# A change to a kernel

A Trainium2 kernel in Tile. Each change is traced through the code before it is run; then its result is given, and at the end why.

## The reference

~~~python
import jax, jax.numpy as jnp
from jax import lax
import numpy as np
D_MODEL = 2048
BATCH = 1
SEQ = 512
DEPTH = 2
CHUNK = 64
D_MIX = D_MODEL
D_GLA = D_MIX // 2
D_ATT = D_MIX - D_GLA
GLA_HEADS = 4
GLA_DK = D_GLA // 2 // GLA_HEADS
GLA_DV = D_GLA // GLA_HEADS
GLA_KW = GLA_HEADS * GLA_DK
GLA_GATE_RANK = 16
GLA_TAU = 16.0
ATT_HEADS = 8
ATT_HD = D_ATT // ATT_HEADS
LEFT_CHUNKS = 8
BAND = (LEFT_CHUNKS + 1) * CHUNK
REL_CLIP = 128
N_REL = 2 * REL_CLIP + 1
EPS = 1e-6
SPLIT_SIZES = (GLA_KW, GLA_KW, D_GLA, D_GLA, GLA_GATE_RANK, D_ATT, D_ATT, D_ATT, D_ATT)
D_IN = GLA_KW * 2 + D_GLA * 2 + GLA_GATE_RANK + D_ATT * 4
kernel_name = "hymba_gla_chunkattn_sandwich"
def rmsnorm(x, g):
    xf = x.astype(jnp.float32)
    y = xf * lax.rsqrt(jnp.mean(xf * xf, axis=-1, keepdims=True) + EPS) * g.astype(jnp.float32)
    return y.astype(x.dtype)
def split_columns(z):
    points = []
    acc = 0
    for s in SPLIT_SIZES[:-1]:
        acc += s
        points.append(acc)
    return jnp.split(z, points, axis=-1)
def gla_chunk_causal(q, k, v, log_a):
    out_dtype = v.dtype
    B, S, H, DK = q.shape
    DV = v.shape[-1]
    nc = S // CHUNK
    qf = q.astype(jnp.float32).reshape(B, nc, CHUNK, H, DK) * (DK ** -0.5)
    kf = k.astype(jnp.float32).reshape(B, nc, CHUNK, H, DK)
    vf = v.astype(jnp.float32).reshape(B, nc, CHUNK, H, DV)
    L = jnp.cumsum(log_a.astype(jnp.float32).reshape(B, nc, CHUNK, H, DK), axis=2)
    L_end = L[:, :, -1]
    k_dec = kf * jnp.exp(L_end[:, :, None] - L)
    U = jnp.einsum('bnchk,bnchv->bnhkv', k_dec, vf)
    A = jnp.exp(L_end)
    def step(state, inp):
        a, u = inp
        new = a[..., None] * state + u
        return new, new
    init = jnp.zeros((B, H, DK, DV), jnp.float32)
    _, states = lax.scan(step, init, (jnp.swapaxes(A, 0, 1), jnp.swapaxes(U, 0, 1)))
    states = jnp.swapaxes(states, 0, 1)
    o = jnp.einsum('bnchk,bnhkv->bnchv', qf, states)
    return o.reshape(B, S, H, DV).astype(out_dtype)
def chunk_band_attention(q, k, v, rel_bias):
    B, S, H, D = q.shape
    nc = S // CHUNK
    qc = q.reshape(B, nc, CHUNK, H, D)
    pad = ((0, 0), (LEFT_CHUNKS * CHUNK, 0), (0, 0), (0, 0))
    kp = jnp.pad(k, pad).reshape(B, nc + LEFT_CHUNKS, CHUNK, H, D)
    vp = jnp.pad(v, pad).reshape(B, nc + LEFT_CHUNKS, CHUNK, H, D)
    band_idx = jnp.arange(nc)[:, None] + jnp.arange(LEFT_CHUNKS + 1)[None, :]
    kb = kp[:, band_idx].reshape(B, nc, BAND, H, D)
    vb = vp[:, band_idx].reshape(B, nc, BAND, H, D)
    scores = jnp.einsum('bnqhd,bnkhd->bnhqk', qc, kb,
                        preferred_element_type=jnp.float32) * (D ** -0.5)
    qi = jnp.arange(CHUNK)[:, None] + LEFT_CHUNKS * CHUNK
    kj = jnp.arange(BAND)[None, :]
    rel = jnp.clip(qi - kj, -REL_CLIP, REL_CLIP) + REL_CLIP
    bias = rel_bias.astype(jnp.float32)[:, rel]
    key_chunk = band_idx - LEFT_CHUNKS
    valid = jnp.repeat(key_chunk >= 0, CHUNK, axis=1)
    scores = jnp.where(valid[None, :, None, None, :], scores + bias[None, None], -jnp.inf)
    p = jax.nn.softmax(scores, axis=-1).astype(v.dtype)
    o = jnp.einsum('bnhqk,bnkhd->bnqhd', p, vb)
    return o.reshape(B, S, H, D)
def hybrid_layer(x, w_in, w_out, g_pre, g_post, w_alpha, b_alpha, g_gla, g_att, rel_bias):
    B, S, _ = x.shape
    h = rmsnorm(x, g_pre)
    z = h @ w_in
    gq, gk, gv, gg, ga, aq, ak, av, ag = split_columns(z)
    log_a = jax.nn.log_sigmoid((ga @ w_alpha + b_alpha).astype(jnp.float32)) / GLA_TAU
    o_gla = gla_chunk_causal(gq.reshape(B, S, GLA_HEADS, GLA_DK),
                             gk.reshape(B, S, GLA_HEADS, GLA_DK),
                             gv.reshape(B, S, GLA_HEADS, GLA_DV),
                             log_a.reshape(B, S, GLA_HEADS, GLA_DK))
    o_gla = rmsnorm(o_gla, g_gla.reshape(GLA_HEADS, GLA_DV)).reshape(B, S, D_GLA)
    o_gla = o_gla * jax.nn.silu(gg)
    o_att = chunk_band_attention(aq.reshape(B, S, ATT_HEADS, ATT_HD),
                                 ak.reshape(B, S, ATT_HEADS, ATT_HD),
                                 av.reshape(B, S, ATT_HEADS, ATT_HD), rel_bias)
    o_att = rmsnorm(o_att, g_att.reshape(ATT_HEADS, ATT_HD)).reshape(B, S, D_ATT)
    o_att = o_att * jax.nn.silu(ag)
    y = jnp.concatenate([o_gla, o_att], axis=-1) @ w_out
    return x + rmsnorm(y, g_post)
def setup_inputs(seed: int = 0) -> dict:
    key = jax.random.key(seed)
    ks = jax.random.split(key, 10)
    x = jax.random.normal(ks[0], (BATCH, SEQ, D_MODEL), jnp.float32)
    w_in = jax.random.normal(ks[1], (DEPTH, D_MODEL, D_IN), jnp.float32) * (D_MODEL ** -0.5)
    w_out = jax.random.normal(ks[2], (DEPTH, D_MIX, D_MODEL), jnp.float32) * (D_MIX ** -0.5)
    g_pre = 1.0 + 0.02 * jax.random.normal(ks[3], (DEPTH, D_MODEL), jnp.float32)
    g_post = 1.0 + 0.02 * jax.random.normal(ks[4], (DEPTH, D_MODEL), jnp.float32)
    w_alpha = jax.random.normal(ks[5], (DEPTH, GLA_GATE_RANK, GLA_KW), jnp.float32) * (GLA_GATE_RANK ** -0.5)
    b_alpha = 0.1 * jax.random.normal(ks[6], (DEPTH, GLA_KW), jnp.float32)
    g_gla = 1.0 + 0.02 * jax.random.normal(ks[7], (DEPTH, D_GLA), jnp.float32)
    g_att = 1.0 + 0.02 * jax.random.normal(ks[8], (DEPTH, D_ATT), jnp.float32)
    rel_bias = 0.1 * jax.random.normal(ks[9], (DEPTH, ATT_HEADS, N_REL), jnp.float32)
    return {"x": x, "w_in": w_in, "w_out": w_out, "g_pre": g_pre, "g_post": g_post,
            "w_alpha": w_alpha, "b_alpha": b_alpha, "g_gla": g_gla, "g_att": g_att,
            "rel_bias": rel_bias}
def reference(x, w_in, w_out, g_pre, g_post, w_alpha, b_alpha, g_gla, g_att, rel_bias):
    h = x
    for l in range(DEPTH):
        h = hybrid_layer(h, w_in[l], w_out[l], g_pre[l], g_post[l], w_alpha[l], b_alpha[l],
                         g_gla[l], g_att[l], rel_bias[l])
    return h
_drawn_inputs = setup_inputs
def setup_inputs(seed=0):
    import zlib
    import numpy as np
    out = dict(_drawn_inputs(seed))
    spreads = {}
    factors = {}
    for name, (base, spread) in spreads.items():
        noise = np.random.default_rng([zlib.crc32(name.encode()), seed]).standard_normal(out[name].shape)
        drawn = base * np.exp(spread * noise) if base else spread * noise
        out[name] = __import__('jax').numpy.asarray(drawn.astype(out[name].dtype))
    for name, factor in factors.items():
        out[name] = (out[name] * factor).astype(out[name].dtype)
    return out
~~~

## The kernel

This version passes the check below. Parts that the changes do not touch are left out, as marked.

~~~python
# ... lines 1 to 4 stand in the diff
from concourse._compat import with_exitstack
F32 = mybir.dt.float32
F32R = mybir.dt.float32r
BF16 = mybir.dt.bfloat16
AF = mybir.ActivationFunctionType
ALU = mybir.AluOpType
PSUM = bass.MemoryType.PSUM
DRAM = bass.MemoryType.DRAM
P = 128
L = 2
S = 512
D = 2048
W = 512
NT = S // P
KT = D // P
NCH = KT // 2
NB_IN = 14
NB = NB_IN + D // W
EPS = 1e-6
QS = 128 ** -0.5
NEG = -3.0e38
(AG0, AG1, GG0, GG1, GK, GQ, GV0, GV1, AV0, QK01, QK23, AV1, QK45, QK67) = range(NB_IN)
@with_exitstack
def hybrid_trunk(
# ... lines 29 to 34 stand in the diff
    g_cols: bass.AP,
    g_post: bass.AP,
    rel: bass.AP,
    consts: bass.AP,
    out: bass.AP,
):
    nc = tc.nc
    cpool = ctx.enter_context(tc.tile_pool(name="cpool", bufs=1))
    slots = ctx.enter_context(tc.tile_pool(name="slots", bufs=1))
    ring = ctx.enter_context(tc.tile_pool(name="ring", bufs=4))
    tmp = ctx.enter_context(tc.tile_pool(name="tmp", bufs=8))
    small = ctx.enter_context(tc.tile_pool(name="small", bufs=6))
# ... lines 47 to 49 left out
    def act_table(name):
        tc.keep_in_program_order(nc.scalar.preload_act_table_set(name))
    act_table("silu_and_others")
    serial = [0]
    def nm(s):
        serial[0] += 1
        return f"{s}_{serial[0]}"
    def slot(tag, shape, dtype=F32):
        return slots.tile([P] + shape, dtype, tag=tag, name=nm(tag))
    def rtile(tag, shape=(2, W), dtype=F32, bufs=4):
        return ring.tile([P] + list(shape), dtype, tag=tag, name=nm(tag), bufs=bufs)
    def t2(shape=(512,), dtype=F32):
        return tmp.tile([P] + list(shape), dtype, tag="t2", name=nm("t2"))
    def ev():
        return tmp.tile([P, 512], F32, tag="ev", name=nm("ev"), bufs=6)
    def sgt(shape):
        return tmp.tile([P] + shape, F32, tag="sg", name=nm("sg"), bufs=2)
    def sm(cols, tag="sm", bufs=None):
        return small.tile([P, cols], F32, tag=tag, name=nm(tag), **({"bufs": bufs} if bufs else {}))
    def aux():
        return ps_ax.tile([P, 512], F32, tag="ax", name=nm("ax"))
    def dram(shape, name):
        return dpool.tile(shape, F32, tag=name, name=name)
    x_mid = dram([S, D], "x_mid")
    sg_d = [[dram([S, 1024], f"sg{l}{h}") for h in range(2)] for l in range(L)]
    sa_d = [{(n, c): dram([P, 1024], f"{n}{l}{c}") for n in ("S1", "S2", "S3", "S4", "A22") for c in range(4)} for l in range(L)]
    so_d = [{(n, c): dram([P, 1024], f"o{n}{l}{c}") for n in ("S1", "S2", "S3", "S4") for c in range(4)} for l in range(L)]
    oa_d = [{(h, c): dram([P, 1024], f"oa{l}{h}{c}") for h in range(2) for c in range(4)} for l in range(L)]
# ... lines 78 to 83 stand in the diff
        nc.scalar.copy(hi, src)
        nc.vector.tensor_tensor(out=lo, in0=src, in1=hi.bitcast(F32), op=ALU.subtract)
    def split_scaled(hi, lo, src, scale):
        nc.scalar.activation(hi, src, AF.Copy, scale=scale)
        nc.vector.scalar_tensor_tensor(
            out=lo, in0=src, scalar=scale, in1=hi.bitcast(F32), op0=ALU.mult, op1=ALU.subtract
        )
    gcol = cpool.tile([P, L * 2 * KT], F32, tag="gcol", name="gcol")
# ... lines 92 to 97 left out
    CO = (0, 4, 1, 5, 2, 6, 3, 7)
    OO = (5, 4, 7, 6, 2, 3, 0, 1)
    PAIRS = ((GG0, GG1), (AV0, AV1), (QK01, QK23), (QK45, QK67), (GK, GQ), (GV0, GV1))
    W23 = (NB_IN + 2, NB_IN + 3)
    FIRST = (
        [("P1", c) for c in range(4)] + [("P5", c) for c in range(4)]
        + [("P6", 0), ("P3", 0), ("P6", 1), ("P3", 1), ("P6", 2), ("P6", 3), ("P3", 2), ("P3", 3)]
    )
# ... lines 106 to 125 stand in the diff
                p["r", c] = self.fetch(rtile("raw"), b1, top)
            elif k == "P6":
                p["r", c] = self.fetch(rtile("raw"), b1, bottom)
            elif k == "P7" and end:
                p["r", c] = self.fetch(rtile("raw"), b1, top)
                p["r2", c] = self.fetch(rtile("raw"), b1, bottom)
            elif k == "P7":
                p["r", c] = self.fetch(rtile("raw"), b0, top)
            elif k == "P2":
# ... lines 135 to 137 left out
                self.a = rtile("sa", (2, 512), F32R)
                nc.sync.dma_start(flat(self.a), src)
        def high(self):
# ... lines 141 to 153 left out
            self.wh = rtile("wh", dtype=F32R)
            last_cast[0] = nc.scalar.copy(self.wh, src).ins
        def low(self):
            self.wl = rtile("wl", dtype=F32R, bufs=3)
            nc.vector.tensor_tensor(out=self.wl, in0=self.src, in1=self.wh.bitcast(F32), op=ALU.subtract)
            if self.kind == "P2":
                h = self.pair["H", self.c]
# ... lines 161 to 168 stand in the diff
            stream += [Job(l, k, c, b0, b1, pr) for k, c in PROD]
        for b in (NB_IN, NB_IN + 1):
            stream += [Job(l, "std", c, b) for c in OO]
        pr = {}
        stream += [Job(l, k, c, *W23, pr) for k, c in PROD_END]
    done = {"load": 0, "high": 0, "low": 0}
    cursor = [0]
    def prepare(what, n):
        while done[what] < min(n, len(stream)):
            getattr(stream[done[what]], what)()
            done[what] += 1
# ... lines 180 to 191 left out
    tasks = []
# ... lines 193 to 207 left out
    def until(cond):
        while not cond():
            assert tasks or delayed
            pump(1)
# ... lines 212 to 215 left out
        def __init__(self, rate, skip=0):
# ... lines 217 to 224 left out
    def std_gemm(l, blk, outs, chunks, operand, evac, rate=0.0, skip=0, lag=0):
        pss = {o: ps_mm.tile([P, W], F32, tag="mm", name=nm("mm")) for o in outs}
        pace = Pace(rate, skip)
        outs, n = list(outs), len(chunks)
        order = [(i, o) for i in range(n - lag) for o in outs]
        order += [(i, o) for o in outs for i in range(n - lag, n)]
        jobs = {}
        for i, o in order:
            c = chunks[i]
            if i not in jobs:
                jobs[i] = take(l, blk, "std", c)
            job = jobs[i]
            a = operand(o // 2, c)
            for kk in range(2):
                t = slice(kk * 256 + (o % 2) * P, kk * 256 + (o % 2 + 1) * P)
                ops = ((0, job.wh), (0, job.wl), (1, job.wh))
                for m, (part, rhs) in enumerate(ops):
                    nc.tensor.matmul(
                        pss[o], a[:, part, t], rhs[:, kk, :],
                        start=(i == 0 and kk == 0 and m == 0),
                        stop=(i == n - 1 and kk == 1 and m == 2),
                    )
            if o == outs[-1] and (i < n - lag or i == n - 1):
                ahead()
            if i == n - 1:
                evac(o, pss[o])
# ... lines 251 to 257 stand in the diff
        target = {"P1": "X", "P5": "Y", "P6": "X", "P3": "Y", "P7": "X", "P2": "Y", "P4": "X"}
        starts = ["P1", "P5", "P2"]
        if end:
            target.update(P2="Z", P4="Y")
            starts.append("P4")
        prod = PROD_END if end else PROD
        pace = Pace(rate, skip)
        keep = {}
        def copies(name, src):
# ... lines 267 to 288 stand in the diff
            a = job.a if job.a is not None else A[{"P1": (0, 0, c), "P2": (1, 0, c), "P4": (1, 1, c)}[k]]
            out_ps = acc[target[k]]
            fresh = k in starts and c == 0
            for kk in range(2):
                if feature_major:
                    for ft in range(4):
                        f = slice(ft * P, (ft + 1) * P)
                        tok = slice(kk * 256, (kk + 1) * 256)
                        dst = out_ps[ft // 2][:, (ft % 2) * 256 : (ft % 2 + 1) * 256]
# ... lines 298 to 304 left out
                else:
                    for t in ts:
                        tok = slice(kk * 256 + t * P, kk * 256 + (t + 1) * P)
# ... lines 308 to 345 left out
    def settled(src, comb):
        if comb is None:
            return src
        z = t2()
        comb(z)
        return z
# ... lines 352 to 357 left out
    def square_sum(out_ss, pieces):
        n = len(pieces)
        ss = sm(5)
        nc.gpsimd.memset(ss[:, n : n + 1], EPS)
        for i, a in enumerate(pieces):
            j = t2((a.shape[-1],), BF16)
            nc.scalar.activation(j, a, AF.Square, scale=D ** -0.5, accum_out=ss[:, i : i + 1])
        nc.vector.tensor_reduce(out=out_ss, in_=ss[:, : n + 1], axis=mybir.AxisListType.X, op=ALU.add)
    A21 = ("g8", "g11", "g0", "g1")
    KEEP = ("g14", "g15", "g2", "g3")
# ... lines 368 to 407 stand in the diff
                for j in range(2):
                    nc.tensor.transpose(
# ... lines 410 to 436 stand in the diff
            op = slot(tags[stage[0] % 4], [2, 512], F32R)
            stage[0] += 1
            with tc.issue_after(last_cast[0]):
                split(op[:, 0, :], op[:, 1, :], src)
            nc.gpsimd.dma_start(dst[name, c], flat(op))
        for c in range(4):
# ... lines 443 to 456 left out
    def token_sums(l):
        return make_sums(sa_d[l], STAGE, lambda c: (full[0, c][:, 0, :], full[0, c][:, 1, :], full[1, c][:, 0, :], full[1, c][:, 1, :]))
    def output_sums(l):
        def parts(c):
            tiles = [t2() for _ in range(4)]
            for half in range(2):
                nc.sync.dma_start(
                    tiles[2 * half].rearrange("p (k n) -> p k n", k=2),
                    of_att[l][c][:, :, half * 256 : (half + 1) * 256],
                )
                nc.sync.dma_start(tiles[2 * half + 1], of_gla[l][half, c])
            return tiles
# ... lines 469 to 477 stand in the diff
    for i in range(10):
        nc.tensor.matmul(ps_w, warm[:, 0:P], warm, start=True, stop=True)
    nc.gpsimd.memset(mhalf, -0.5)
    nc.vector.tensor_copy(later, cst[:, P : 2 * P])
    fg_weights = {}
    def load_forget_gate(l):
        wga = [slot(tag, [n, 96], F32R) for tag, n in (("g6", 10), ("g7", 6))]
        wga_f = t2((KT, 16))
        nc.sync.dma_start(wga_f, w_ga[l].rearrange("p (k r) -> p k r", k=KT))
        raw = slot("g12", [2, 512])
# ... lines 488 to 490 left out
        wal, gaT = fac[0:98, 0, :], fac[0:98, 1, :]
        yield
        for k0, tl in ((0, wga[0]), (10, wga[1])):
            n = tl.shape[1]
            parts = tl.rearrange("p k (g c r) -> p k g c r", g=3, c=2)
            for g in range(3):
                split(parts[:, :, g, 0, :], parts[:, :, g, 1, :], wga_f[:, k0 : k0 + n, :])
            yield
        nc.scalar.copy(wal, raw[0:98, 0, :])
        nc.vector.tensor_tensor(
            out=wal[64:97, :], in0=raw[64:97, 0, :], in1=wal[64:97, :].bitcast(F32), op=ALU.subtract
# ... lines 502 to 526 stand in the diff
            for half in range(2):
                for k in range(2 * KT):
                    kt, i = k // 2, k % 2
                    op = A[kt // 8, half, (kt // 2) % 4]
                    nc.tensor.matmul(
                        ps[0:96, half * 256 : (half + 1) * 256], wga[kt // 10][:, kt % 10, :],
                        op[:, i, (kt % 2) * 256 : (kt % 2 + 1) * 256],
                        start=(k == 0), stop=(k == 2 * KT - 1),
# ... lines 535 to 541 stand in the diff
            )
            nc.gpsimd.dma_start(fac_d[l][0:98], flat(fac)[0:98])
            yield
        def forget_gate_decay():
            fac = slot("g8", [2, 512], F32R)
            nc.sync.dma_start(flat(fac)[0:98], fac_d[l][0:98])
            wal, gaT = fac[0:98, 0, :], fac[0:98, 1, :]
# ... lines 549 to 588 left out
            fgate["done"] = True
            yield
        def operand_in(half, ch):
            key = (ch // 4, half, ch % 4)
            if key not in fresh:
                until(lambda: key in A)
# ... lines 595 to 604 stand in the diff
        act_table("natural_log_exp_and_others")
        av = {}
        AVT = {1: ("g0", "g1"), 0: ("g2", "g3")}
        def av_consume(j, h, t, src, comb):
            if (j, h) not in av:
# ... lines 610 to 616 stand in the diff
        biases = {}
        HEADS = (2, 3, 0, 1, 6, 7, 4, 5)
        def load_bias(n):
            if n >= 8:
                return
# ... lines 622 to 629 stand in the diff
        class Head:
            def __init__(self, hd, qk, s):
                self.hd = hd
                self.qh, self.ql, self.kh, self.kl = (z[:, s, :] for z in qk)
                self.lsum, self.ss = sm(4), sm(4)
                self.prob, self.pt = {}, {}
                self.ps_o = None
            def scores(self, i):
                lk = (i + 1) * P
                n = max(lk, 256)
                t = slice(i * P, (i + 1) * P)
                ps = aux()
                nc.tensor.matmul(ps[:, :n], self.qh[:, t], self.kh[:, :n], start=True, stop=False)
# ... lines 643 to 652 stand in the diff
                    self.el = sm(4)
                    nc.vector.scalar_tensor_tensor(
                        out=self.el, in0=self.lsum, scalar=EPS, in1=self.lsum, op0=ALU.mult, op1=ALU.mult
                    )
                    load_bias(HEADS.index(self.hd) + 2)
            def trans(self, i):
                lk = (i + 1) * P
                ps = aux()
# ... lines 661 to 667 left out
            def mix(self, i):
                hd = self.hd
# ... lines 670 to 684 left out
            def gate(self):
                v, cf = sm(4), sm(4)
                nc.vector.tensor_tensor(out=v, in0=self.ss, in1=self.el, op=ALU.add)
                rsqrt(cf, v)
                for i in range(NT):
                    dst = self.sg[:, i, :]
                    nc.vector.scalar_tensor_tensor(
                        out=dst, in0=self.ps_o[:, i * P : (i + 1) * P], scalar=cf[:, i : i + 1], in1=dst,
                        op0=ALU.mult, op1=ALU.mult,
                    )
            def turn(self):
                c, kk = self.hd // 2, self.hd % 2
                if kk == 0:
                    turned[c] = [slot(tag, [2, 512], F32R) for tag in ("g16", "g17")]
                ps = aux()
                for t in range(NT):
                    nc.tensor.transpose(ps[:, t * P : (t + 1) * P], self.sg[:, t, :], ident)
                kt = 8 + self.hd
# ... lines 703 to 742 left out
        def qk_consume(p):
            sets = {}
            def f(j, h, b, src, comb):
                if j not in sets:
                    if (p, j) == (1, 0):
                        until(lambda: 2 in heads_done)
                    sets[j] = [slot(tag, [2, 512], F32R) for tag in QKT[p, j]]
                z = settled(src, comb).rearrange("p (f n) -> p f n", f=2)
# ... lines 751 to 766 stand in the diff
        def transpose_q(t, z):
            yield
            ps = aux()
            for f in range(4):
                nc.tensor.transpose(ps[:, f * P : (f + 1) * P], z[:, f * P : (f + 1) * P], ident)
            for i in range(2):
# ... lines 773 to 777 left out
        def kq_consume(j, h, t, src, comb):
            if j:
                if not gqT:
                    until(lambda: 6 in heads_done)
                    gqT.extend(slot(tag, [2, 512]) for tag in ("g12", "g13"))
                tasks.insert(0, transpose_q(2 * h + t, settled(src, comb)))
                return
            if not kdh:
# ... lines 786 to 794 stand in the diff
        og = {}
        class Unit:
            def __init__(self, h, p, gvh, gvl, prev):
                self.h, self.p, self.gvh, self.gvl = h, p, gvh, gvl
                self.st = slot(f"g{9 + p}", [4, 256])
                self.prev = prev.st[:, 3, :] if p else None
            def outer(self):
# ... lines 802 to 805 left out
                for tt in range(2):
                    ops = []
                    for cc in range(2):
                        r = slice(cc * 64, (cc + 1) * 64)
                        kh, kl = kdh[p][r, tt, hk], kdl[p][r, tt, hk]
# ... lines 811 to 818 left out
            def states(self):
                h, p = self.h, self.p
                tag = "sg" if (2 * h + p) % 2 else "bias"
                self.sg = tmp.tile([P, 2, 256], F32, tag=tag, name=nm(tag), bufs=2)
# ... lines 823 to 860 left out
            def gate(self):
                for tt in range(2):
                    nc.vector.scalar_tensor_tensor(
                        out=self.sg[:, tt, :], in0=self.ps_o[:, tt * 256 : (tt + 1) * 256],
                        scalar=self.r[:, tt : tt + 1], in1=self.sg[:, tt, :], op0=ALU.mult, op1=ALU.mult,
                    )
            def turn(self):
# ... lines 868 to 880 left out
                for f in range(2):
                    kt = 2 * h + f
                    nc.scalar.activation(
                        full_o[:, f * 256 : (f + 1) * 256], ps[:, f * 256 : (f + 1) * 256], AF.Copy,
                        scale=gcol[:, l * 2 * KT + KT + kt : l * 2 * KT + KT + kt + 1],
# ... lines 886 to 918 left out
        gvh, gvl = {}, {}
# ... lines 920 to 922 left out
        def fetch_operands(k, c):
            passed.add((k, c))
            for i in range(4):
                if ("P1", 3) in passed and 2 * i in heads_done and (0, i) not in op_att:
                    op_att[0, i] = slot(f"a11{i}", [2, 512], F32R)
                    nc.sync.dma_start(flat(op_att[0, i]), oa_d[l][0, i])
            if k == "P4":
                i = OO[c] - 4
                op_att[1, i] = rtile("sa", (2, 512), F32R)
                nc.sync.dma_start(flat(op_att[1, i]), oa_d[l][1, i])
        def gv_consume(j, h, t, src, comb):
            if (j, h) not in gvh:
# ... lines 935 to 941 stand in the diff
        A.clear()
        def operand_out(half, ch):
            if ch >= 4:
                return op_att[half, ch - 4]
            until(lambda: (half, ch) in og)
            return og[half, ch]
# ... lines 948 to 971 left out
        def finish_token(t, xs):
# ... lines 973 to 976 left out
            end = last and t == NT - 1
            step = 512 if end else xs[0].shape[-1]
            for i in range(D // step):
                h, o = i * step // 1024, i * step % 1024
                xt, yt = piece(xs, i * step, step), ys[t, h][:, o : o + step]
# ... lines 982 to 997 left out
        std_gemm(l, NB_IN, range(NT), OO, operand_out, out_evac(0), rate=1.7, lag=1)
# ... lines 999 to 1007 left out
        def w_consume(j, h, t, src, comb):
            o = 2 * h + t
            z = t2()
            comb(z)
            project(o, 2 + j, z, gains[j])
            if (j, h, t) == (0, 0, 1):
                for i in range(8):
                    del A[i // 4, 0, i % 4]
                tasks.append(finish(0, xs0))
# ... lines 1017 to 1023 stand in the diff
        if not last:
            tasks.append(finish(1, xs1))
    for l in range(L):
        layer(l)
    drain()
_OUTS = [((S, D), "float32")]
def kernel(**inputs):
    import numpy as np
    import concourse.bacc as _bacc
    from concourse.bass_utils import run_bass_kernel_spmd as _run
    inp = {k: np.asarray(v) for k, v in inputs.items()}
# ... lines 1035 to 1043 left out
    wb = np.stack(blocks, axis=1)
    wb = wb.reshape(L, NB, NCH, 2, P, W).transpose(0, 1, 2, 4, 3, 5).reshape(L, NB, NCH, P, 2 * W)
    w_ga = w_in[:, :, ga : ga + 16].reshape(L, KT, P, 16).transpose(0, 2, 1, 3).reshape(L, P, KT * 16)
    wal = np.concatenate([inp["w_alpha"]] * 6 + [inp["b_alpha"][:, None, :]] * 2, axis=1)
    go = np.concatenate([inp["g_gla"], inp["g_att"]], axis=1)
    gcols = np.concatenate([inp["g_pre"].reshape(L, KT, P), go.reshape(L, KT, P)], axis=1)
    gcols = gcols.transpose(2, 0, 1).reshape(P, L * 2 * KT)
    rb = inp["rel_bias"]
    ext = np.concatenate([np.repeat(rb[:, :, -1:], 384, axis=2), rb[:, :, 255:0:-1], rb[:, :, 0:1]], axis=2)
    rel = np.broadcast_to(ext[:, :, None, :], ext.shape[:2] + (P, 640))
    i = np.arange(P)
    same = (i[:, None] // 64) == (i[None, :] // 64)
# ... lines 1056 to 1063 stand in the diff
    arrays, args = {}, []
    for name, a in arrays_in.items():
        a = np.ascontiguousarray(a)
        arrays[f"in_{name}_dram"] = a
        args.append(nc.dram_tensor(f"in_{name}_dram", a.shape, mybir.dt.from_np(a.dtype), kind="ExternalInput").ap())
    for i, (shape, dtype) in enumerate(_OUTS):
        args.append(nc.dram_tensor(f"out_{i}_dram", shape, mybir.dt.from_np(np.dtype(dtype)), kind="ExternalOutput").ap())
# ... lines 1071 to 1074 left out
~~~

## The check

Each version is built for the chip and then run in the instruction-level simulator with its race detector on. The run must end, and the outputs must be finite and agree with the reference within bounds. A version can fail by a data race, a semaphore race, a deadlock, NaN or inf, wrong values, a read of memory that it has not written, or a refusal by the build. The simulator fills memory that was never written with NaN and refuses most reads of bytes that still belong to an earlier tile. Tile gives a tile its slot at its first write; tiles of one tag take their slots in the order in which the code first writes them, while other ready work may be reordered; a deadlock over slots is found when the kernel is built.

## Change 1, to the kernel above

~~~diff
--- before.py
+++ after.py
@@ -1,4 +1,4 @@
-from contextlib import ExitStack
+from contextlib import ExitStack, nullcontext
 import concourse.bass as bass
 import concourse.tile as tile
 from concourse import mybir
@@ -29,6 +29,7 @@
     ctx: ExitStack,
     tc: tile.TileContext,
     x: bass.AP,
+    xt: bass.AP,
     w: bass.AP,
     w_ga: bass.AP,
     w_alpha: bass.AP,
@@ -78,6 +79,7 @@
     of_att = [[dram([P, 2, 512], f"fa{l}{c}") for c in range(4)] for l in range(L)]
     of_gla = [{(h, c): dram([P, 512], f"fg{l}{h}{c}") for h in range(2) for c in range(4)} for l in range(L)]
     fac_d = [dram([P, 1024], f"fac{l}") for l in range(L)]
+    r_d = [dram([S, 1], f"r{l}") for l in range(L)]
     def flat(t):
         return t.bitcast(F32).rearrange("p a b -> p (a b)")
     def split(hi, lo, src):
@@ -106,20 +108,31 @@
     PROD = FIRST + [(p, c) for p in ("P7", "P2", "P4") for c in range(4)]
     PROD_END = FIRST + [(p, c) for p in ("P2", "P7", "P4") for c in range(4)]
     LEFT = {"P5": "S1", "P6": "S2", "P3": "S4", "P7": "S3", "P4": "A22"}
-    last_cast = [None]
+    last_cast, last_load = [None], [None]
+    rows = {}
     class Job:
         def __init__(self, l, kind, c, b0, b1=None, pair=None):
             self.l, self.kind, self.c, self.b0, self.b1, self.pair = l, kind, c, b0, b1, pair
             self.a = None
         def fetch(self, tile_, blk, c):
-            nc.sync.dma_start(tile_, w[self.l, blk, c].rearrange("p (k n) -> p k n", k=2))
+            last_load[0] = nc.sync.dma_start(tile_, w[self.l, blk, c].rearrange("p (k n) -> p k n", k=2)).ins
             return tile_
         def load(self):
             k, c, p, b0, b1 = self.kind, self.c, self.pair, self.b0, self.b1
             end = b0 == W23[0]
             top, bottom = (c + 4, c) if end else (c, c + 4)
             if k == "std":
-                self.raw = self.fetch(rtile("raw"), b0, c)
+                i = done["load"]
+                if i < NCH:
+                    load_columns(i, 0)
+                    self.raw = self.fetch(rtile("raw"), b0, c)
+                    load_columns(i, 1)
+                else:
+                    self.raw = self.fetch(rtile("raw"), b0, c)
+                if NCH - 1 <= i < NCH + 3:
+                    half, j = divmod(i - NCH + 1, 2)
+                    with tc.issue_after(last_load[0]):
+                        rows[half, j] = load_row(half, j, x, nc.sync)
             elif k == "P1":
                 p["H", c] = self.fetch(rtile("H"), b0, top)
             elif k == "P5":
@@ -161,8 +174,8 @@
                 nc.vector.tensor_tensor(out=h, in0=h, in1=self.src, op=ALU.add)
     stream = []
     for l in range(L):
-        stream += [Job(l, "std", c, AG0) for c in CO]
-        stream += [Job(l, "std", c, AG0) for c in CO]
+        for _ in range(min(l, 1) + 1):
+            stream += [Job(l, "std", c, AG0) for c in CO]
         stream += [Job(l, "std", c, AG1) for c in CO]
         for b0, b1 in PAIRS:
             pr = {}
@@ -251,7 +264,7 @@
             pace()
     A = {}
     roles = ["XY", "YX"]
-    def fast_gemm(l, pair, consume, rate=0.0, skip=0, feature_major=False, after=None, end=False, lag=0):
+    def fast_gemm(l, pair, consume, rate=0.0, skip=0, feature_major=False, after=None, end=False, lag=0, scaled=True):
         b0 = pair[0]
         acc = {n: [ps_mm.tile([P, W], F32, tag="mm", name=nm("mm")) for _ in range(2)] for n in roles[0]}
         roles.reverse()
@@ -267,22 +280,31 @@
             keep[name] = []
             for t in range(2):
                 e = ev()
-                nc.scalar.copy(e, src[t])
+                if scaled:
+                    nc.scalar.activation(e, src[t], AF.Copy, scale=inv_rms(l, 2 * (name == "p5") + t))
+                else:
+                    nc.scalar.copy(e, src[t])
                 keep[name].append(e)
-        def combine(a, b, op):
+        def combine(ps, h, t, kept, sign, op):
             def f(dst):
-                nc.vector.tensor_tensor(out=dst, in0=a, in1=b, op=op)
+                if scaled:
+                    r = (inv_rms if sign > 0 else neg_inv_rms)(l, 2 * h + t)
+                    nc.vector.scalar_tensor_tensor(out=dst, in0=ps, scalar=r, in1=kept, op0=ALU.mult, op1=op)
+                elif sign > 0:
+                    nc.vector.tensor_tensor(out=dst, in0=ps, in1=kept, op=op)
+                else:
+                    nc.vector.tensor_tensor(out=dst, in0=kept, in1=ps, op=ALU.subtract)
             return f
         def finished(k, t):
             x_, y_ = acc["X"][t], acc["Y"][t]
             if k == "P3":
-                consume(1, 0, t, None, combine(y_, keep["x"][t], ALU.subtract))
+                consume(1, 0, t, None, combine(y_, 0, t, keep["x"][t], 1, ALU.subtract))
             elif k == "P7":
-                consume(1, 1, t, None, combine(keep["p5"][t], x_, ALU.subtract))
+                consume(1, 1, t, None, combine(x_, 1, t, keep["p5"][t], -1, ALU.add))
             elif k == "P2":
-                consume(0, 0, t, None, combine(acc[target[k]][t], keep["p1"][t], ALU.add))
+                consume(0, 0, t, None, combine(acc[target[k]][t], 0, t, keep["p1"][t], 1, ALU.add))
             elif k == "P4" and end:
-                consume(0, 1, t, None, combine(y_, keep["x"][t], ALU.add))
+                consume(0, 1, t, None, combine(y_, 1, t, keep["x"][t], 1, ALU.add))
             elif k == "P4":
                 consume(0, 1, t, x_, None)
         def matmuls(job, k, c, ts):
@@ -368,40 +390,66 @@
     STAGE = ("g16", "g17", "g4", "g5")
     XS0 = (("g6", "g7"), ("g12", "g13"))
     XS1 = ("g9", "g10")
+    def load_row(half, j, src, q):
+        t = 2 * half + j
+        if half == 0:
+            row = [slot(tag, [1024]) for tag in XS0[j]]
+        elif j == 0:
+            row = [slot(tag, [1024]) for tag in XS1]
+        else:
+            row = [tmp.tile([P, 512], F32, tag=tag, name=nm(tag), bufs=2) for tag in ("bias", "bias", "sg", "sg")]
+        o = 0
+        for z in row:
+            q.dma_start(z, src[t * P : (t + 1) * P, o : o + z.shape[-1]])
+            o += z.shape[-1]
+        return row
     def load_tokens(half, src, q):
-        xs = []
-        for j in range(2):
-            t = 2 * half + j
-            if half == 0:
-                row = [slot(tag, [1024]) for tag in XS0[j]]
-            elif j == 0:
-                row = [slot(tag, [1024]) for tag in XS1]
-            else:
-                row = [tmp.tile([P, 512], F32, tag=tag, name=nm(tag), bufs=2) for tag in ("bias", "bias", "sg", "sg")]
-            o = 0
-            for z in row:
-                q.dma_start(z, src[t * P : (t + 1) * P, o : o + z.shape[-1]])
-                o += z.shape[-1]
-            xs.append(row)
-        return xs
+        return [load_row(half, j, src, q) for j in range(2)]
     def piece(row, c0, n):
         wd = row[0].shape[-1]
         return row[c0 // wd][:, c0 % wd : c0 % wd + n]
     full = {}
-    def prep_half(l, half, xs):
-        ss, r = sm(2), sm(2)
+    columns = set()
+    def full_tile(half, c):
+        return rtile("H") if half == 0 else slot(KEEP[c], [2, 512])
+    def load_columns(i, half):
+        kh, c = divmod(CO[i], 4)
+        if kh == 0:
+            full[half, c] = full_tile(half, c)
+        with tc.issue_after(last_load[0]) if last_load[0] else nullcontext():
+            last_load[0] = nc.sync.dma_start(full[half, c][:, kh, :], xt[half, CO[i]]).ins
+        columns.add(i)
+    norm = [small.tile([P, 3, NT], F32, tag="norm", name=nm("norm"), bufs=2) for _ in range(L)]
+    normed = set()
+    def inv_rms(l, t):
+        return norm[l][:, 0, t : t + 1]
+    def neg_inv_rms(l, t):
+        return norm[l][:, 1, t : t + 1]
+    def rms(l, t):
+        return norm[l][:, 2, t : t + 1]
+    def token_norms(l, half, xs):
+        cols = slice(2 * half, 2 * half + 2)
+        ss = sm(2)
         for j in range(2):
             square_sum(ss[:, j : j + 1], xs[j])
             yield
+        r = norm[l][:, 0, cols]
         rsqrt(r, ss)
+        nc.vector.tensor_scalar(out=norm[l][:, 1, cols], in0=r, scalar1=-1.0, scalar2=None, op0=ALU.mult)
+        nc.vector.tensor_tensor(out=norm[l][:, 2, cols], in0=ss, in1=r, op=ALU.mult)
         for j in range(2):
-            for z in xs[j]:
-                nc.vector.tensor_scalar(out=z, in0=z, scalar1=r[:, j : j + 1], scalar2=None, op0=ALU.mult)
-            yield
+            t = 2 * half + j
+            nc.gpsimd.dma_start(r_d[l][t * P : (t + 1) * P, :], inv_rms(l, t))
+        normed.add((l, half))
+        yield
+    def norm_row(l, tok, n):
+        z = t2((tok.stop - tok.start,))
+        nc.sync.dma_start(z[0:n], r_d[l][tok, :].rearrange("s o -> o s").partition_broadcast(n))
+        return z
+    def prep_chunk(l, half, ch, xs):
         base = l * 2 * KT
-        h_end = next((i for i, z in enumerate(stream) if z.l == l - 1 and z.b0 == W23[0] and z.kind == "P4"), 0) + 1
-        for ch in CO:
-            kh, c = divmod(ch, 4)
+        kh, c = divmod(ch, 4)
+        if l:
             ps = aux()
             for kk in range(2):
                 kt = 2 * ch + kk
@@ -410,27 +458,45 @@
                         ps[:, kk * 256 + j * P : kk * 256 + (j + 1) * P], piece(xs[j], kt * P, P), ident
                     )
             if kh == 0:
-                while half == 0 and l and done["low"] < min(h_end + c, len(stream)):
+                h_end = next(i for i, z in enumerate(stream) if z.l == l - 1 and z.b0 == W23[0] and z.kind == "P4")
+                while half == 0 and done["low"] < min(h_end + 1 + c, len(stream)):
                     yield
-                full[half, c] = rtile("H") if half == 0 else slot(KEEP[c], [2, 512])
-            dst = full[half, c][:, kh, :]
-            for kk in range(2):
-                kt = 2 * ch + kk
-                nc.scalar.activation(
-                    dst[:, kk * 256 : (kk + 1) * 256], ps[:, kk * 256 : (kk + 1) * 256], AF.Copy,
-                    scale=gcol[:, base + kt : base + kt + 1],
-                )
-            if half == 0:
-                op = slot(f"a1{kh + 1}{c}", [2, 512], F32R)
-            elif kh == 0:
-                op = slot(A21[c], [2, 512], F32R)
+                full[half, c] = full_tile(half, c)
+        dst = full[half, c][:, kh, :]
+        for kk in range(2):
+            kt = 2 * ch + kk
+            g, d = gcol[:, base + kt : base + kt + 1], dst[:, kk * 256 : (kk + 1) * 256]
+            if l:
+                nc.scalar.activation(d, ps[:, kk * 256 : (kk + 1) * 256], AF.Copy, scale=g)
+            elif kk:
+                nc.vector.tensor_scalar(out=d, in0=d, scalar1=g, scalar2=None, op0=ALU.mult)
             else:
-                op = rtile("sa", (2, 512), F32R)
-            split(op[:, 0, :], op[:, 1, :], dst)
-            if half and kh:
-                nc.gpsimd.dma_start(sa_d[l]["A22", c], flat(op))
-            A[kh, half, c] = op
-            yield
+                nc.scalar.activation(d, d, AF.Copy, scale=g)
+        if half == 0:
+            op = slot(f"a1{kh + 1}{c}", [2, 512], F32R)
+        elif kh == 0:
+            op = slot(A21[c], [2, 512], F32R)
+        else:
+            op = rtile("sa", (2, 512), F32R)
+        split(op[:, 0, :], op[:, 1, :], dst)
+        if half and kh:
+            nc.gpsimd.dma_start(sa_d[l]["A22", c], flat(op))
+        A[kh, half, c] = op
+        yield
+    def prep_half(l, half, xs):
+        for ch in CO:
+            yield from prep_chunk(l, half, ch, xs)
+        yield from token_norms(l, half, xs)
+    def prep_first():
+        for i, ch in enumerate(CO):
+            while i not in columns:
+                yield
+            for half in range(2):
+                yield from prep_chunk(0, half, ch, None)
+        for half in range(2):
+            while (half, 1) not in rows:
+                yield
+            yield from token_norms(0, half, [rows[half, j] for j in range(2)])
     def make_sums(dst, tags, parts):
         stage = [0]
         def put(name, c, src):
@@ -469,9 +535,7 @@
         return make_sums(so_d[l], ("g0", "g1", "g2", "g3"), parts)
     nc.scalar.dma_start(gcol, g_cols)
     nc.scalar.dma_start(cst, consts)
-    xs_first = load_tokens(0, x, nc.sync)
-    prepare("load", 2)
-    xs_second = load_tokens(1, x, nc.sync)
+    prepare("load", 4)
     warm = t2((S,), BF16)
     nc.vector.memset(warm, 0.0)
     ps_w = aux()
@@ -502,25 +566,29 @@
         )
         fg_weights[l] = (wga, raw, fac, wal, gaT)
         yield
-    tasks.append(prep_half(0, 0, xs_first))
-    tasks.append(prep_half(0, 1, xs_second))
+    tasks.append(prep_first())
     tasks.append(load_forget_gate(0))
     def layer(l):
         last = l == L - 1
-        act_table("silu_and_others")
-        def gate(half, q, t, src):
+        if l:
+            act_table("silu_and_others")
+        def gate(half, q, t, src, scale=1.0):
             dst = t2()
-            nc.scalar.activation(dst, src, AF.Silu)
+            nc.scalar.activation(dst, src, AF.Silu, scale=scale)
             nc.gpsimd.dma_start(sg_d[l][half][t * P : (t + 1) * P, q * W : (q + 1) * W], dst)
         def gate_evac(half, q):
             def f(o, ps):
-                gate(half, q, o, ps)
+                until(lambda: (l, o // 2) in normed)
+                gate(half, q, o, ps, inv_rms(l, o))
             return f
         def gate_consume(j, h, t, src, comb):
-            gate(0, j, 2 * h + t, settled(src, comb))
+            t += 2 * h
+            gate(0, j, t, settled(src, comb), 1.0 if comb is not None else inv_rms(l, t))
         decay = []
         fgate = {}
         a_end = sm(32, "a_end", 2)
+        def until_normed(half):
+            assert (l, half) in normed
         def forget_gate():
             wga, raw, fac, wal, gaT = fg_weights[l]
             ps = aux()
@@ -535,7 +603,9 @@
                     )
                     if k % 8 == 7:
                         yield
-            nc.vector.tensor_copy(raw[0:96, 1, :], ps[0:96, :])
+            until_normed(1)
+            row = norm_row(l, slice(0, S), 96)
+            nc.vector.tensor_tensor(out=raw[0:96, 1, :], in0=ps[0:96, :], in1=row[0:96, :], op=ALU.mult)
             nc.scalar.copy(gaT, raw[0:98, 1, :])
             nc.vector.tensor_tensor(
                 out=gaT[32:64, :], in0=raw[32:64, 1, :], in1=gaT[32:64, :].bitcast(F32), op=ALU.subtract
@@ -595,10 +665,15 @@
                 fresh.add(key)
             return A[key]
         fresh = set()
-        std_gemm(l, AG0, (0, 1), CO, operand_in, gate_evac(1, 0), rate=1.2)
-        tasks.append(token_sums(l))
-        tasks.append(forget_gate())
-        std_gemm(l, AG0, (2, 3), CO, operand_in, gate_evac(1, 0), rate=0.8)
+        if l:
+            std_gemm(l, AG0, (0, 1), CO, operand_in, gate_evac(1, 0), rate=1.2)
+            tasks.append(token_sums(l))
+            tasks.append(forget_gate())
+            std_gemm(l, AG0, (2, 3), CO, operand_in, gate_evac(1, 0), rate=0.8)
+        else:
+            tasks.append(token_sums(l))
+            tasks.append(forget_gate())
+            std_gemm(l, AG0, range(NT), CO, operand_in, gate_evac(1, 0), rate=1.0, lag=2)
         std_gemm(l, AG1, range(NT), CO, operand_in, gate_evac(1, 1), rate=1.3, lag=2)
         drain()
         fast_gemm(l, PAIRS[0], gate_consume)
@@ -610,7 +685,7 @@
                 av[j, h] = slot(AVT[j][h], [2, 512])
             dst = av[j, h][:, t, :]
             if comb is None:
-                nc.scalar.copy(dst, src)
+                nc.scalar.activation(dst, src, AF.Copy, scale=inv_rms(l, 2 * h + t))
             else:
                 comb(dst)
         fast_gemm(l, PAIRS[1], av_consume)
@@ -622,8 +697,7 @@
             b = tmp.tile([P, 512], F32, tag="bias", name=nm("bias"), bufs=2)
             src = rel[l, HEADS[n]]
             nc.sync.dma_start(b, bass.AP(tensor=src.tensor, offset=src.offset + 127, ap=[[639, P], [1, 512]]))
-            nc.scalar.activation(b, b, AF.Copy, scale=-1.0)
-            nc.vector.memset(b[0:64, 448:512], -NEG)
+            nc.vector.memset(b[0:64, 448:512], NEG)
             biases[HEADS[n]] = b
         heads_done = set()
         turned = {}
@@ -643,10 +717,11 @@
                 nc.tensor.matmul(ps[:, :n], self.qh[:, t], self.kl[:, :n], start=False, stop=False)
                 nc.tensor.matmul(ps[:, :n], self.ql[:, t], self.kh[:, :n], start=False, stop=True)
                 pr = self.prob[i] = t2((lk,))
+                nc.scalar.activation(pr, biases[self.hd][:, 512 - lk : 512], AF.Copy, scale=rms(l, i))
                 nmx = sm(1)
                 nc.vector.tensor_tensor_reduce(
-                    out=pr, in0=ps[:, :lk], in1=biases[self.hd][:, 512 - lk : 512], op0=ALU.add, op1=ALU.min,
-                    scale=1.0, scalar=-NEG, accum_out=nmx,
+                    out=pr, in0=ps[:, :lk], in1=pr, op0=ALU.add, op1=ALU.min,
+                    scale=neg_inv_rms(l, i), scalar=-NEG, accum_out=nmx,
                 )
                 nc.scalar.activation(pr, pr, AF.Exp, bias=nmx, scale=-1.0, accum_out=self.lsum[:, i : i + 1])
                 if i == 0:
@@ -751,16 +826,19 @@
                 hs = slice(h * 256, (h + 1) * 256)
                 hi, lo = sets[j][2 * b][:, :, hs], sets[j][2 * b + 1][:, :, hs]
                 if b == 0:
-                    split_scaled(hi, lo, z, -QS)
+                    split_scaled(hi, lo, z, QS)
                 else:
+                    nc.vector.tensor_tensor(
+                        out=z, in0=z, in1=norm_row(l, hs, P).unsqueeze(1).to_broadcast([P, 2, 256]), op=ALU.mult
+                    )
                     split(hi, lo, z)
                 if h and b:
                     tasks.append(attend(4 * p + 2 * j, sets[j]))
             return f
         load_bias(0)
         load_bias(1)
-        fast_gemm(l, PAIRS[2], qk_consume(0), rate=2.1, feature_major=True)
-        fast_gemm(l, PAIRS[3], qk_consume(1), rate=2.1, feature_major=True)
+        fast_gemm(l, PAIRS[2], qk_consume(0), rate=2.1, feature_major=True, scaled=False)
+        fast_gemm(l, PAIRS[3], qk_consume(1), rate=2.1, feature_major=True, scaled=False)
         until(lambda: 0 in heads_done)
         tasks.insert(0, forget_gate_decay())
         kdh, kdl, gqT = [], [], []
@@ -786,9 +864,14 @@
                 until(lambda: "done" in fgate)
                 kdh.extend(slot(tag, [2, 512], F32R) for tag in ("g8", "g11"))
                 kdl.extend(slot(tag, [2, 512], F32R) for tag in ("g14", "g15"))
-            kd = settled(src, comb)
-            z = kd if comb is not None else t2()
-            nc.vector.tensor_tensor(out=z, in0=kd, in1=decay[h][:, t, :], op=ALU.mult)
+            z = settled(src, comb)
+            if comb is None:
+                kd, z = z, t2()
+                nc.vector.scalar_tensor_tensor(
+                    out=z, in0=kd, scalar=inv_rms(l, 2 * h + t), in1=decay[h][:, t, :], op0=ALU.mult, op1=ALU.mult
+                )
+            else:
+                nc.vector.tensor_tensor(out=z, in0=z, in1=decay[h][:, t, :], op=ALU.mult)
             split(kdh[h][:, t, :], kdl[h][:, t, :], z)
         fast_gemm(l, PAIRS[4], kq_consume, rate=2.1)
         gla_done = set()
@@ -935,7 +1018,10 @@
                 until(lambda: 4 in heads_done)
                 gvh[j, h] = slot(GV[j][h], [2, 512], F32R)
                 gvl[j, h] = slot(GV[j][2 + h], [2, 512], F32R)
-            split(gvh[j, h][:, t, :], gvl[j, h][:, t, :], settled(src, comb))
+            if comb is None:
+                split_scaled(gvh[j, h][:, t, :], gvl[j, h][:, t, :], src, inv_rms(l, 2 * h + t))
+            else:
+                split(gvh[j, h][:, t, :], gvl[j, h][:, t, :], settled(src, comb))
             if h and t:
                 tasks.append(gla_heads(j, [gvh[j, p] for p in range(2)], [gvl[j, p] for p in range(2)]))
         fast_gemm(l, PAIRS[5], gv_consume, rate=2, after=fetch_operands)
@@ -1017,7 +1103,7 @@
             if last and (j, h) == (0, 1):
                 for _ in finish_token(o, xs1[t]):
                     pass
-        fast_gemm(l, W23, w_consume, rate=3, end=True, lag=3 if last else 0)
+        fast_gemm(l, W23, w_consume, rate=3, end=True, lag=3 if last else 0, scaled=False)
         for c in range(4):
             del A[1, 1, c]
         drain()
@@ -1056,8 +1142,9 @@
     later = np.where(same & (i[:, None] > i[None, :]), 1.0 / 16.0, 0.0)
     ind = np.where((i[:, None] // 64) == np.arange(2)[None, :], 1.0 / 16.0, 0.0)
     consts = np.concatenate([np.eye(P), later, ind, np.ones((P, P))], axis=1).astype(np.float32)
+    xt = inp["x"].reshape(2, 256, NCH, 2, P).transpose(0, 2, 4, 3, 1).reshape(2, NCH, P, 512)
     arrays_in = {
-        "x": inp["x"].reshape(S, D), "w": wb, "w_ga": w_ga, "w_alpha": wal, "g_cols": gcols,
+        "x": inp["x"].reshape(S, D), "xt": xt, "w": wb, "w_ga": w_ga, "w_alpha": wal, "g_cols": gcols,
         "g_post": inp["g_post"], "rel": rel, "consts": consts,
     }
     nc = _bacc.Bacc("TRN2", target_bir_lowering=False, num_devices=1, dynamic_dma_scratch_size=2048)
~~~

### Trace

1. The diff, in order.
 - Imports and arguments: `nullcontext`, a DRAM input `xt`, and DRAM tiles `r_d[l]` of [512, 1].
 - `Job`: `last_load` and `rows` are new. The first eight loads also load `xt` columns into `full` (tag "H", or the `KEEP` slots). Loads 7 to 10 also load token rows (g6, g7, g12, g13, g9, g10, "bias", "sg").
 - Stream: AG0 appears once in layer 0.
 - `fast_gemm`: `copies` and `combine` gain a scale by 1/rms, under `scaled`.
 - Prep: `norm` tiles [P, 3, 4] hold r, -r and rms. Rows are no longer normalised in place. `prep_first` serves layer 0.
 - Gates, forget gate, AV, K decay and GV apply r late.
 - Attention: the bias keeps its sign, the mask is `NEG`, q is scaled by `QS`, k by a row of r, and the bias by rms.
 - Host: `xt` is built and passed.

2. Host layout. `reshape(2, 256, NCH, 2, P).transpose(0, 2, 4, 3, 1)` puts x[256·half + tok, 256·ch + 128·kk + p] at xt[half, ch][p, 256·kk + tok]. The transposes wrote column kk·256 + j·128 + tok, which is the same place. The argument order x, xt, w matches `arrays_in`. The local `xt` in `finish_token` is that function's own name. Closed.

3. `load_columns`, by hand. With `CO = (0,4,1,5,2,6,3,7)`, trip 0 gives kh=0, c=0 and creates `full[0,0]` and `full[1,0]`. Trip 1 gives kh=1, c=0 and reuses them. Trip 6 gives c=3, kh=0, and trip 7 gives kh=1. "H" has four buffers and takes four tiles. `prep_chunk` waits on `columns`, then scales in place with `gcol`: ScalarE for kk=0, VectorE for kk=1. Each byte is written by the DMA before its in-place read. The first call has `last_load[0]` from no load, so `nullcontext()` is taken.

4. Can `until(lambda: (l, o // 2) in normed)` spin for ever? Row (0,1) comes with load 8 and row (1,1) with load 10. With `lag=2`, the first evacuation follows takes 0 to 7, and `ahead()` last ran after chunk 5. Whether eleven loads have been issued by o=2 depends on `ahead`, `take` and `pump`, which are left out. This stays open and cannot be charged as a fault.

5. Slots of the rows. g6, g7 and g12 are taken by `load_row(0, ...)` and later by `load_forget_gate(0)`. The task for the latter stands behind `prep_first`, which ends after `token_norms` has read the rows. The order in which `pump` serves tasks is left out; with the first task served first, the rows come first. No printed line contradicts that. The DMAs under `issue_after(last_load[0])` follow loads 7 to 10, whose raw slots are freed by casts of jobs 3 to 6; those need matmuls but no row. No cycle is visible.

6. Norm values. `square_sum` adds EPS, so ss = mean + EPS. `rsqrt(r, ss)` gives r, slot 1 is -r, and slot 2 is ss·r = sqrt(ss). `token_norms` writes all three before `normed.add`. The tag "norm" has two buffers for two tiles, so nothing is evicted.

7. `combine` signs.
 - P3 was y - x. Now it is ps·r - kept, with kept scaled by the same row's r, since "x" uses half 0 and the consumer is (1, 0).
 - P7 was p5 - x. Now it is ps·(-r) + kept, with "p5" from half 1.
 - P2 adds.
 - The end pair passes `scaled=False`, and its branches match the old ones.
 - P4 with `comb` None reaches consumers raw. `gate_consume`, `av_consume`, `kq_consume` for j=0 and `gv_consume` each multiply by r there.
 - Gq for j=1 is unscaled when `comb` is None: `transpose_q(2 * h + t, settled(src, comb))`. P4 delivers j=0 only (`consume(0, 1, t, x_, None)`), and j=1 always arrives through P3 or P7 with a scaled combine. Closed.

8. K scaling in `qk_consume`. For b=1 from P4, z is a PSUM view, and `tensor_tensor(out=z, in0=z, in1=norm_row(...))` writes fp32 PSUM in place from VectorE, with one PSUM input and one SBUF input. The Trainium skill's PSUM page allows 4-byte writes and one PSUM tensor input. The accumulation is finished by then. `norm_row` reads `r_d`, written by `token_norms` before the `drain()` that precedes the pairs. How `partition_broadcast` treats a [1, n] view is not shown; open, and not charged.

9. Score algebra. The old q carried -QS and the bias was negated, so the result was -(s + bias). The new order is pr = bias·rms, then (ps + pr)·(-r) = -(r·ps + bias), because r·rms = 1. The minimum with `scalar=-NEG` gives minus the maximum, and `Exp(scale=-1, bias=nmx)` is unchanged. The algebra holds for ordinary biases.

10. Does the mask survive `nc.scalar.activation(pr, biases[self.hd][:, 512 - lk : 512], AF.Copy, scale=rms(l, i))`? The mask is `nc.vector.memset(b[0:64, 448:512], NEG)` with `NEG = -3.0e38`. The slice 512-lk:512 includes columns 448 to 511 for every i (lk = 128, 256, 384, 512), so masked elements are always multiplied by rms. The largest fp32 is 3.4028e38, so the product stays finite only while rms < 1.134.

11. Layer 0: x is standard normal over 2048 columns, so rms is about 1 with a deviation near 0.016. A maximum over 512 tokens is about 1.05, giving about -3.15e38. That is finite, and multiplying by -r brings it back to 3e38.

12. Layer 1: its input is x + rmsnorm(y)·g_post. The second term has rms near 1, and y comes from random projections nearly uncorrelated with x, so rms is about 1.41 for tokens in general. Then -3e38 · 1.41 = -4.2e38, beyond fp32, and `pr` receives -inf. The Trainium skill's ScalarE page says that the scale is applied as an fp32 fused multiply-add, so no wider value is kept.

13. What follows from -inf? (ps + -inf)·(-r) = +inf, the minimum ignores it, and Exp(-inf) = 0. The probabilities, and so the output, would be the correct finite ones. The infinity is therefore on the way, not in the output. The old code wrote -NEG directly and multiplied it by no rms; its mask met only an addition of modest scores, which cannot carry 3e38 past the limit.

14. Remaining places. `until_normed(1)` asserts inside the forget gate, whose task stands behind the norms. Gate activations take a [P, 1] scale, legal on ScalarE. `split_scaled` with a PSUM source and a pointer scalar is legal on VectorE. P1 loads now stand at stream index 16 instead of 24 and share "H" with `full[0, c]`; the pumps in AG1 (32 at rate 1.3) leave time for the token sums, though their yields are left out.

15. Ranking. The overflow of the scaled mask in layer 1 occurs on every schedule, at the first head of layer 1. The load depth in step 4 and the broadcast view in step 8 are only possible faults. The forecast is an infinity on the way in the attention bias of layer 1. What speaks for a pass is that it vanishes in the exponential, should the run test outputs alone.

Verdict before the run: it produces NaN or inf (chance of passing: 24 in 100).

### Result

The version produced NaN or inf.

~~~text
NonfiniteError: dt.float32@bias_1952_10168_set:[[512, 128], [1, 512]]_scaled_and_biased has 4096 nonfinite elements, 6.25%
~~~

## Trying a fix

Step 12 found it. The message's 4096 nonfinite elements of 128 by 512, 6.25%, are the 64 by 64 block `b[0:64, 448:512]`, and `scaled_and_biased` names the Copy's product with rms. A repair must lower the mask's magnitude at the memset, leaving `NEG` as the minimum's seed.

~~~diff
--- before.py
+++ after.py
@@ -698,5 +698,5 @@
             src = rel[l, HEADS[n]]
             nc.sync.dma_start(b, bass.AP(tensor=src.tensor, offset=src.offset + 127, ap=[[639, P], [1, 512]]))
-            nc.vector.memset(b[0:64, 448:512], NEG)
+            nc.vector.memset(b[0:64, 448:512], 1.0e-8 * NEG)
             biases[HEADS[n]] = b
         heads_done = set()
~~~

The mask becomes -3e30, so its product with any rms here is finite. After the factor -r it is about +3e30: it loses the minimum to ordinary scores, and its exponential is still zero. The patch changes one constant, with no new tile, dependence or slot. What remains is a fault later in layer 1 that this stop hid, such as a race or a wrong value; a pass is likely. Chance of passing: 90 in 100.

The patched version passed the check.

The run confirms that, with the smaller mask, the check finds no infinity on the way and no second fault behind it; the patched version was not run on a chip. The patch cures the fault: the scaled mask stays finite and its exponential is still 0. It adds no order and gives up no part of the change. The printed lines show no other mask to mend. The try's word "must" is too strong: a mask written into `pr` after the Copy, and so never multiplied by rms, would also have kept that product finite.

## Why change 1 failed

The rule is fp32 range arithmetic on the code; the message shows that the simulator checks the scaled intermediate. The passing kernel multiplied the bias only by -1.0 and then wrote `-NEG`, so the mask met no rms. On a chip, not run, the patch likely changes no output: -inf would become +inf, and the Trainium skill's ScalarE page gives exp of -Inf as 0.

The trace in hindsight. The forecast was right. Step 12 decided it, with the limit from step 10, and step 13 correctly foresaw an infinity on the way; that the exponential would absorb it was not tested, because the check stopped at the Copy. One detail is false, without effect on the verdict: step 3 says that `prep_chunk` waits on `columns`, but that wait, `while i not in columns:`, stands in `prep_first`. Steps 4 and 5 rested on left-out lines of `ahead`, `take` and `pump`, step 14 on the left-out yields of the token sums, and step 8 on an unseen broadcast view. The patched version differs from the failing one only by the mask, so those doubts are settled for the simulator: no deadlock and no refusal came from them.

To carry over. When a change multiplies a mask constant that used to be only added, multiply the constant by the largest factor of every layer and compare it with the fp32 limit, because this simulator objects to an infinite intermediate even where the exponential would turn it into 0.
